# A change to a kernel

A Trainium2 kernel in raw Bass. Each change is traced through the code before it is run; then its result is given, and at the end why.

## The inputs

From the reference program:

~~~python
D_MODEL = 1024
BATCH = 1
SEQ = 256
DEPTH = 1
HEAD_DIM = 64
MOBA_HEADS = 8
MOBA_BLOCK = 256
MOBA_TOPK = 3
MOBA_Q_CHUNK = 16
SWA_Q_HEADS = 8
SWA_KV_HEADS = 2
SWA_WINDOW = 128
MEM_LEN = 256
XATTN_HEADS = 4
XATTN_HEAD_DIM = 128
N_GROUPS = 4
EXPERTS_PER_GROUP = 8
EXPERT_TOPK = 2
D_EXPERT = 256
RMS_EPS = 1e-6
NEG = -1e30
MOBA_WIDTH = MOBA_HEADS * HEAD_DIM
SWA_Q_WIDTH = SWA_Q_HEADS * HEAD_DIM
SWA_KV_WIDTH = SWA_KV_HEADS * HEAD_DIM
IN_SPLITS = (MOBA_WIDTH, MOBA_WIDTH, MOBA_WIDTH,
             SWA_Q_WIDTH, SWA_KV_WIDTH, SWA_KV_WIDTH,
             D_MODEL, D_MODEL)
IN_WIDTH = sum(IN_SPLITS)
kernel_name = "hybrid_moba_swa_gated_hiermoe"
_drawn_inputs = setup_inputs
def setup_inputs(seed: int = 0) -> dict:
    key = jax.random.key(seed)
    ks = jax.random.split(key, 24)
    L, D = DEPTH, D_MODEL
    f32 = jnp.float32
    nrm = lambda k, shape, fan_in: jax.random.normal(k, shape, f32) * (fan_in ** -0.5)
    gain = lambda k, shape: 1.0 + 0.02 * jax.random.normal(k, shape, f32)
    return {
        "x": jax.random.normal(ks[0], (BATCH, SEQ, D), f32),
        "mem": jax.random.normal(ks[1], (BATCH, MEM_LEN, D), f32),
        "mix_norm_g": gain(ks[2], (L, D)),
        "w_in": nrm(ks[3], (L, D, IN_WIDTH), D),
        "moba_out_w": nrm(ks[4], (L, MOBA_WIDTH, D), MOBA_WIDTH),
        "swa_out_w": nrm(ks[5], (L, SWA_Q_WIDTH, D), SWA_Q_WIDTH),
        "swa_sinks": 0.5 * jax.random.normal(ks[6], (L, SWA_Q_HEADS), f32),
        "mix_out_w": nrm(ks[7], (L, D, D), D),
        "xattn_norm_g": gain(ks[8], (L, D)),
        "mem_norm_g": gain(ks[9], (L, D)),
        "xattn_wq": nrm(ks[10], (L, D, XATTN_HEADS * XATTN_HEAD_DIM), D),
        "xattn_wkv": nrm(ks[11], (L, D, 2 * XATTN_HEADS * XATTN_HEAD_DIM), D),
        "xattn_wo": nrm(ks[12], (L, XATTN_HEADS * XATTN_HEAD_DIM, D), XATTN_HEADS * XATTN_HEAD_DIM),
        "ffn_norm_g": gain(ks[13], (L, D)),
        "router_group_w": nrm(ks[14], (L, D, N_GROUPS), D),
        "router_group_b": 0.01 * jax.random.normal(ks[15], (L, N_GROUPS), f32),
        "router_expert_w": nrm(ks[16], (L, D, N_GROUPS * EXPERTS_PER_GROUP), D),
        "router_expert_b": 0.01 * jax.random.normal(ks[17], (L, N_GROUPS * EXPERTS_PER_GROUP), f32),
        "expert_w_gate": nrm(ks[18], (L, N_GROUPS, EXPERTS_PER_GROUP, D, D_EXPERT), D),
        "expert_w_up": nrm(ks[19], (L, N_GROUPS, EXPERTS_PER_GROUP, D, D_EXPERT), D),
        "expert_w_down": nrm(ks[20], (L, N_GROUPS, EXPERTS_PER_GROUP, D_EXPERT, D), D_EXPERT),
        "final_norm_g": gain(ks[21], (D,)),
    }
def setup_inputs(seed=0):
    import zlib
    import numpy as np
    out = dict(_drawn_inputs(seed))
    spreads = {}
    factors = {'xattn_norm_g': 8.0,
     'mem_norm_g': 8.0,
     'router_group_b': 200.0,
     'router_expert_b': 42.488,
     'final_norm_g': 20.814,
     'ffn_norm_g': 8.0}
    for name, (base, spread) in spreads.items():
        noise = np.random.default_rng([zlib.crc32(name.encode()), seed]).standard_normal(out[name].shape)
        drawn = base * np.exp(spread * noise) if base else spread * noise
        out[name] = __import__('jax').numpy.asarray(drawn.astype(out[name].dtype))
    for name, factor in factors.items():
        out[name] = (out[name] * factor).astype(out[name].dtype)
    return out
~~~

## The kernel

This version passes the check below. Parts that the changes do not touch are left out, as marked.

~~~python
from contextlib import ExitStack
import concourse.bass as bass
from concourse import mybir
P = 128
class HalvesByK:
    def __init__(self, first, second, each):
        self.parts, self.each = (first, second), each
    def __getitem__(self, index):
        part, k = divmod(index[1], self.each)
        return self.parts[part][(index[0], k, *index[2:])]
def hybrid_layer(nc, x, mem, mix_norm_g, w_in, moba_out_w, swa_out_w, swa_sinks, mix_out_w, xattn_norm_g,
                 mem_norm_g, xattn_wq, xattn_wkv, xattn_wo, ffn_norm_g, router_group_w, router_group_b,
# ... lines 13 to 17 left out
    T, D = x.shape[1], x.shape[2]
    TT, KD = T // P, D // P
# ... lines 20 to 25 left out
    NE, FE = NG * EPG, expert_w_gate.shape[4]
    KF = FE // P
    WIN = 32
    QE = P // WIN
    QUADS = NE // QE
    ROUNDS = T // WIN
    EPS, NEG, BIG = 1e-6, -1e30, -3e38
    UNLISTED = 1000
    CW = 256
# ... lines 35 to 84 left out
    GU_CHUNKS, MOE_CHUNKS = KD, KD + KF * 2
    PAIR_CHUNKS = 2 * MOE_CHUNKS
    ROUND_PAIRS = QUADS // 2
    SLOTS = 24
    LAST_QUAD = 1
    def slot_of_chunk(i):
        return i % SLOTS
# ... lines 92 to 104 left out
    with ctx:
# ... lines 106 to 162 left out
        slots = [slot_pairs[s // 2][:, s % 2 * 2048:(s % 2 + 1) * 2048] for s in range(SLOTS)]
# ... lines 164 to 170 left out
        xg = sb("xg", [P, TT, D], F32, xn_at)
# ... lines 172 to 177 left out
        hidT = sb("hidT", [P, KF, P], F32, own + 2048)
        selwT = sb("selwT", [P, T], F32, own + 4096)
        sel = sb("sel", [P, TT, QE, WIN], F32, own + 5120)
# ... lines 181 to 187 left out
        fin_rows = sb("fin_rows", [P, TT, D], F32, slot_at[0])
        fin_half = sb("fin_half", [P, TT, 512], F32, slot_at[1])
        fin_g = sb("fin_g", [P, D], F32, slot_at[2])
        y1_last = sb("y1_last", [P, 512], F32, slot_at[3])
        g_row = sb("g_row", [1, D], F32, slot_at[4])
        ones_row = sb("ones_row", [1, P], F32, slot_at[5])
# ... lines 194 to 211 left out
        picked, both = small("picked", [P, TT, 2, NE], F32R), small("both", [P, TT, NE], F32R)
# ... lines 213 to 224 left out
        mean_sq = sb("mean_sq", [P, 4 + 1, TT, 2], F32)
        mean_eps, rnorm = (sb(n, [P, 4 + 1, TT], F32) for n in ("mean_eps", "rnorm"))
# ... lines 227 to 239 left out
        PJ, SC, PT, PO = ([ctx.enter_context(nc.psum_tensor(f"{n}{i}", [P, 512], F32)) for i in range(2)]
                          for n in ("proj", "score", "probt", "attno"))
        LOGIT, LISTED, COUNTS = SC[0], SC[1], PT[0]
        ACC = ((PO[0], PJ[1]), (PO[1], PT[1]))
        HID_T, SEL_T = PT[0][:, 0:KF * P], SC[1][:, 0:T]
        LAST_UP = PT[0][:, FE:2 * FE]
        LAST_Y1 = (SC[1][:, 0:CW], PT[0][:, 0:CW])
        NT_BANKS = (PT[0], PT[1], SC[0], SC[1])
        VA_BANKS, VX_BANKS, XT_BANKS = PO, PT, PJ
        MIX_BANKS = (PO, SC)
        MERGE_BANKS = ((PJ, PO), (PT, SC))
        MG_BANKS = (PJ[0], PJ[1], PT[0], SC[0])
        NT_BANKS3 = (SC[0], SC[1], PT[1])
        LAST_NT, LAST_XO = (PO[1], SC[1]), (PT[0], PJ[1])
        LOGITS_T = PJ[0]
        def sem(name):
            return ctx.enter_context(nc.semaphore(name))
        x_in = [sem(f"x_in{t}") for t in range(TT)]
        mem_in, first_gain_in, gain_in, small_in, wr_in, fin_in, gm_in = (
            sem(n) for n in ("mem_in", "first_gain_in", "gain_in", "small_in", "wr_in", "fin_in", "gm_in"))
        w_first_in, hi_part, lo_part = (sem(n) for n in ("w_first_in", "hi_part", "lo_part"))
        w_in_sem = [sem(f"w_loaded{i}") for i in range(NW)]
        moe_in = [sem(f"moe_loaded{i}") for i in range(SLOTS)]
        ends_in = [sem(f"first_and_last_loaded{c}") for c in range(MOE_CHUNKS)]
        LAST_LANDED = 48
        last_cols_in = sem("last_columns_loaded")
        c_ident, c_ones, c_misc, c_gain, c_sink = (
            sem(n) for n in ("c_ident", "c_ones", "c_misc", "c_gain", "c_sink"))
        c_gain_ps = sem("c_gain_ps")
        hi_done, lo_done, half_done, ev_act, ev_dve = (
            sem(n) for n in ("hi_done", "lo_done", "half_done", "ev_act", "ev_dve"))
        sq_done, ms_done, rs_done, xn_done, row_ps, row_set = (
            sem(n) for n in ("sq_done", "ms_done", "rs_done", "xn_done", "row_ps", "row_set"))
        nt_ps, nt_hi, nt_lo = (sem(n) for n in ("nt_ps", "nt_hi", "nt_lo"))
        s_ps, s_bias, s_max, s_exp, s_inv, s_norm, pt_ps, pt_sb, pv_ps, mix_hi, mix_lo = (
            sem(n) for n in ("s_ps", "s_bias", "s_max", "s_exp", "s_inv", "s_norm", "pt_ps", "pt_sb", "pv_ps",
                             "mix_hi", "mix_lo"))
        gate_tile_ps = sem("gate_tile_ps")
        sig_done, mg_part, mg_sum, mg_ps, mg_hi, mg_lo = (
            sem(n) for n in ("sig_done", "mg_part", "mg_sum", "mg_ps", "mg_hi", "mg_lo"))
        xscale_set = sem("xscale_set")
        xs_ps, xs_max, xs_exp, xs_inv, xs_norm, xpt_ps, xpt_act, xpt_dve, xpv_ps, ox_hi, ox_lo = (
            sem(n) for n in ("xs_ps", "xs_max", "xs_exp", "xs_inv", "xs_norm", "xpt_ps", "xpt_act", "xpt_dve",
                             "xpv_ps", "ox_hi", "ox_lo"))
        fin_g_ps, fin_g_set, ones_row_set = (sem(n) for n in ("fin_g_ps", "fin_g_set", "ones_row_set"))
        h3_act, h3_dve, r_ew, r_weight, r_posm, r_slots, w_step, logits_ps = (
            sem(n) for n in ("h3_act", "h3_dve", "r_ew", "r_weight", "r_posm", "r_slots", "w_step", "logits_ps"))
        r_step, r_top, r_exp, r_mask, pos_ps, trips_set = (
            sem(n) for n in ("r_step", "r_top", "r_exp", "r_mask", "pos_ps", "trips_set"))
        sel_made, gather_ps, moe_x_sb, selT_ps, selT_sb, chunk_used, silu_done, hid_done = (
            sem(n) for n in ("sel_made", "gather_ps", "moe_x_sb", "selT_ps", "selT_sb", "chunk_used",
                             "silu_done", "hid_done"))
        hidT_ps, hidT_sb, y_act, y_dve, y0_ps = (
            sem(n) for n in ("hidT_ps", "hidT_sb", "y_act", "y_dve", "y0_ps"))
        y1_ps, y1_sb_set = sem("y1_ps"), sem("y1_sb_set")
        vx_set = sem("vx_set")
        xo_tile_ps, logits_t_ps, logits_t_set = sem("xo_tile_ps"), sem("logits_t_ps"), sem("logits_t_set")
        vb_set = sem("vb_set")
        slots_moved = sem("slots_moved")
        xg_done, res_copied = sem("xg_done"), sem("res_copied")
        back_ps = [[sem(f"back_ps{t}{half}") for half in range(2)] for t in range(TT)]
        fin_xg, fin_act, fin_dve, out_done = (sem(n) for n in ("fin_xg", "fin_act", "fin_dve", "out_done"))
        block = ctx.enter_context(nc.Block())
        MEM_NORM, X2_NORM, X3_NORM, FINAL_NORM = 1, 2, 3, 4
        V1 = last["vx"]
        def sq_count(n, t):
            return 2 * n + t + 1 if n in (0, MEM_NORM) else 4 + 4 * (n - X2_NORM) + 3 + t
        STEPS = HEADS + 3
        FIRST_UNDER = 6
        XS_BANKS = (SC[0], SC[1], PO[0], PO[1])
# ... lines 310 to 316 left out
        def _(sp):
# ... lines 318 to 324 left out
            def load_whole(i, quad):
                s, c, e0 = slot_of_chunk(i), i % MOE_CHUNKS, quad * QE
                if c < GU_CHUNKS:
                    e, j = divmod(c, 2)
                    src = whole_v[j][:, bass.ds(e0 + e, 1), :]
                else:
                    src = whole_down_v[:, bass.ds(e0 + c - GU_CHUNKS, 1), :]
                sp.dma_start(slots[s][:].unsqueeze(1), src).then_inc(moe_in[s], 16)
            def load_gate_or_up(c, s, e0, arrived):
                kh, j, pair = c // QE, c // 2 % 2, c % 2
                dst = slots[s][:].rearrange("p (e n) -> p e n", e=2)
                for i in range(2):
                    e = e0 + 2 * pair + i
                    sp.dma_start(dst[:, i:i + 1], (wg_v, wu_v)[j][kh, :, e:e + 1, :]).then_inc(arrived, 16)
            def load_down_pair(c, s, e0, arrived):
                kt, pair = divmod(c - GU_CHUNKS, 2)
                dst = slots[s][:].rearrange("p (e d) -> p e d", e=2)
                for i in range(2):
                    e = e0 + 2 * pair + i
                    sp.dma_start(dst[:, i:i + 1], wd_v[kt, :, e:e + 1, :]).then_inc(arrived, 16)
            def load_first(i):
                if i >= MOE_CHUNKS:
                    load_whole(i, 1)
                elif i < GU_CHUNKS:
                    sp.dma_start(slots[i][:].rearrange("p (e n) -> p e n", e=QE), first_v[i % 2][i // 2, :, 0:QE, :])\
                        .then_inc(ends_in[i], 16)
                else:
                    load_down_pair(i, i, 0, ends_in[i])
            def load_last(c):
                s, e0 = slot_of_chunk(LAST_QUAD * MOE_CHUNKS + c), NE - QE
                if c < GU_CHUNKS:
                    load_gate_or_up(c, s, e0, ends_in[c])
                else:
                    half, kt = divmod(c - GU_CHUNKS, KF)
                    parts = 2 if c == MOE_CHUNKS - 1 else 1
                    width = 512 // parts
                    for i in range(parts):
                        col = half * 512 + i * width
                        dst = slots[s][:, i * QE * width:(i + 1) * QE * width].rearrange("p (e d) -> p e d", e=QE)
                        sp.dma_start(dst, wd_v[kt, :, e0:e0 + QE, col:col + width])\
                            .then_inc(last_cols_in if i else ends_in[c], 16)
# ... lines 366 to 424 left out
            more = sp.value_load(trips[0:1, 0:1], min_val=ROUND_PAIRS - 2, max_val=ROUND_PAIRS * ROUNDS - 2)
# ... lines 426 to 429 left out
            for c in range(MOE_CHUNKS):
                sp.wait_ge(chunk_used, more * PAIR_CHUNKS + user_before(3 * MOE_CHUNKS + c))
                load_last(c)
            sp.wait_ge(fin_act, 1)
            for t, half, scaled in ((0, 0, 1), (0, 1, 2), (1, 1, 3)):
                cols = slice(half * 512, (half + 1) * 512)
                sp.wait_ge(fin_dve, scaled)
                sp.dma_start(out[0, t * P:(t + 1) * P, cols], fin_rows[:, t, cols]).then_inc(out_done, 16)
            sp.wait_ge(out_done, 16 * 2 * TT)
        @block.gpsimd
        def _(pool):
# ... lines 441 to 471 left out
            def inverse_root(n):
                for t in range(TT):
                    pool.wait_ge(ms_done, 2 * n + t + 1)
# ... lines 475 to 504 left out
            for t in range(TT):
# ... lines 506 to 510 left out
                pool.tensor_tensor(wboth[:, t], wboth[:, t], wfirst[:, t], ALU.add).then_inc(r_weight, 1)
            inverse_root(FINAL_NORM)
        @block.scalar
        def _(act):
# ... lines 515 to 523 left out
            def squares(n, src, t, half, junk=xn):
                cols = slice(half * 512, (half + 1) * 512)
                act.activation(junk[:, t, cols], src, ACT.Square, scale=float(D) ** -0.5,
                               accum_out=mean_sq[:, n, t, half:half + 1]).then_inc(sq_done, 1)
            def whole_squares(n, rows, t):
                act.activation(xn[:, t], rows[:, t], ACT.Square, scale=float(D) ** -0.5,
                               accum_out=mean_sq[:, n, t, 0:1]).then_inc(sq_done, 1)
            def row_squares(n, rows, t, half):
                act.activation(PO[0][:], rows[:, t, half * 512:(half + 1) * 512], ACT.Square, scale=float(D) ** -0.5,
                               accum_out=mean_sq[:, n, t, half:half + 1]).then_inc(sq_done, 1)
                act.wait_ge(sq_done, 5 + 4 * (n - X2_NORM) + 2 * half + t)
            def unit_hi(n, hi, u):
                act.wait_ge(nt_ps, 4 * n + u + 1)
                for i in range(2):
                    k = 2 * u + i
                    op = act.activation(hi[:, k], NT_BANKS[u][:, i * T:(i + 1) * T], ACT.Copy,
                                        scale=gains[:, n, k:k + 1])
# ... lines 541 to 557 left out
            def evacuate_values():
                act.wait_ge(half_done, 2 * last["va"] + 2)
                for t in range(TT):
                    act.wait_ge(rs_done, t + 1)
                    act.activation(va[:, t], VA_BANKS[t][:], ACT.Copy, scale=rnorm[:, 0, t:t + 1]).then_inc(ev_act, 1)
            def exponentials(j):
                b = j % 2
                act.wait_ge(s_max, s_max_count(j))
                for tt in range(TT):
                    cols = slice(0, P) if tt == 0 else slice(P, SK)
                    for hh in range(2):
                        i = 2 * tt + hh
                        act.activation(scores[:, b, hh, cols], scores[:, b, hh, cols], ACT.Exp,
                                       bias=nmax[:, b, tt, hh:hh + 1], accum_out=rsum[:, b, i:i + 1]).then_inc(s_exp, 1)
# ... lines 572 to 599 left out
            for c in range(FIRST_UNDER):
# ... lines 601 to 607 left out
                if c == 0:
                    act.wait_ge(mem_in, 16)
                    act.wait_ge(sq_done, TT)
# ... lines 611 to 668 left out
            for half in range(2):
                for t in range(TT):
                    row_squares(X2_NORM, xres, t, half)
            step(at["qx"])
            step(last["qx"])
            def xexponentials(h):
                act.wait_ge(xs_max, 2 * h + 2)
                for tt in range(TT):
                    act.activation(xprob[:, h, tt], XS_BANKS[h][:, tt * T:(tt + 1) * T], ACT.Exp,
                                   scale=xscale[:, tt:tt + 1], bias=xnmax[:, h, tt:tt + 1],
                                   accum_out=xsum[:, h, tt:tt + 1]).then_inc(xs_exp, 1)
# ... lines 680 to 699 left out
            def h3_out(u):
                act.wait_ge(nt_ps, 4 * X3_NORM + u + 1)
# ... lines 702 to 705 left out
            for t in range(TT):
                row_squares(X3_NORM, xres, t, 0)
            h3_out(2)
            for t in range(TT):
                act.wait_ge(ev_dve, evac_count(NC - 1) + t)
                row_squares(X3_NORM, xres, t, 1)
            act.wait_ge(logits_t_ps, 1)
            act.activation(logits_t[:], LOGITS_T[:, 0:P], ACT.Copy).then_inc(logits_t_set, 1)
            for t in range(TT):
                act.wait_ge(rs_done, 2 * X3_NORM + t + 1)
                if t:
                    act.wait_ge(logits_ps, 1)
                for h in range(2):
# ... lines 719 to 721 left out
                    act.activation(dst, src, ACT.Copy, scale=rnorm[:, X3_NORM, t:t + 1]).then_inc(xg_done, 1)
            act.wait_ge(r_top, 2)
            for t in range(TT):
                act.activation(g_exp[:, t], g_log[:, t, 0:NG], ACT.Exp, bias=g_neg[:, t:t + 1],
                               accum_out=g_sum[:, t:t + 1]).then_inc(r_exp, 1)
            for t in range(TT):
                act.activation(e2[:, t:t + 1], e_top[:, t, 1:2], ACT.Exp, bias=e_neg[:, t:t + 1]).then_inc(r_exp, 1)
            def expert_quad(n, gate_chunks=GU_CHUNKS):
                act.wait_ge(chunk_used, n * MOE_CHUNKS + gate_chunks)
                act.activation(hid[:], PJ[0][:, 0:FE], ACT.Silu).then_inc(silu_done, 1)
                act.wait_ge(hidT_ps, n + 1)
                act.activation(hidT[:], HID_T.rearrange("p (k s) -> p k s", k=KF), ACT.Copy).then_inc(hidT_sb, 1)
                act.wait_ge(y0_ps, n + 1)
                act.activation(y0_sb[:], SC[0][:], ACT.Copy).then_inc(y_act, 1)
            expert_quad(0)
            act.wait_ge(trips_set, 1)
            more = act.value_load(trips[0:1, 0:1], min_val=ROUND_PAIRS - 2, max_val=ROUND_PAIRS * ROUNDS - 2)
            with act.Fori(0, more + 1) as turn:
                expert_quad(turn * 2 + 1)
                expert_quad(turn * 2 + 2)
            act.wait_ge(chunk_used, more * PAIR_CHUNKS + 3 * MOE_CHUNKS)
            act.dma_start(g_row[:], final_norm_g.rearrange("(a n) -> a n", a=1)).then_inc(fin_in, 16)
# ... lines 744 to 750 stand in the diff
                act.wait_ge(rs_done, 2 * FINAL_NORM + t + 1)
                cols = slice(0, 512 if t else CW)
                act.activation(fin_rows[:, t, cols], fin_half[:, t, cols], ACT.Copy,
                               scale=rnorm[:, FINAL_NORM, t:t + 1]).then_inc(fin_act, 1)
            act.wait_ge(fin_act, TT)
            act.dma_start(out[0, P:T, 0:512], fin_rows[:, 1, 0:512]).then_inc(out_done, 16)
        @block.vector
        def _(dve):
            def means(n, t):
                dve.wait_ge(sq_done, sq_count(n, t))
                dve.tensor_scalar(mean_eps[:, n, t:t + 1], mean_sq[:, n, t, 0:1], mean_sq[:, n, t, 1:2], EPS,
                                  ALU.add, ALU.add).then_inc(ms_done, 1)
            def normalise(n, src, tiles=range(TT)):
                for t in range(TT):
                    means(n, t)
# ... lines 766 to 782 left out
            def bias_and_max(j):
# ... lines 784 to 787 left out
                for hh in range(2):
                    h = 2 * (j % PAIRS) + hh
                    dve.scalar_tensor_tensor(out=scores[:, b, hh], in0=dist[:, int(swa)], scalar=2.0 ** -(h + 1),
                                             in1=SC[hh][:, 0:SK], op0=ALU.mult, op1=ALU.add).then_inc(s_bias, 1)
# ... lines 792 to 796 left out
                if swa:
# ... lines 798 to 803 left out
                    dve.tensor_tensor(sink_arg[:, b].rearrange("p (t h) -> p t h", t=2), nmax[:, b],
                                      sinks[:, h:h + 2].unsqueeze(1).broadcast_to([P, 2, 2]), ALU.add)\
                        .then_inc(s_max, 1)
            sunk = [0]
            def inverse_sums(j):
                b = j % 2
                dve.wait_ge(s_exp, s_exp_count(j))
                if j >= PAIRS:
                    dve.tensor_tensor(rsum[:, b], rsum[:, b], sink_exp[:, b], ALU.add).then_inc(c_sink, 1)
# ... lines 813 to 819 left out
            def evacuate(c):
                k, i, src = kinds[c], kinds[:c].count(kinds[c]), PJ[c % 2]
                if k == "gate":
                    if i % 2:
                        ab, m = divmod(i // 2, 2)
                        dve.wait_ge(rs_done, TT)
                        for t in range(TT):
                            dve.wait_ge(*((half_done, 2 * c + 2) if t else (gate_tile_ps, i // 2 + 1)))
                            dve.tensor_scalar(gates[:, t, ab, m * 512:(m + 1) * 512], PJ[1 - t][:], rnorm[:, 0, t:t + 1],
# ... lines 829 to 833 left out
                if k in ("qa", "qb"):
                    op = dve.scalar_tensor_tensor(out=(qa if k == "qa" else qb)[:, 2 * i:2 * i + 2], in0=two,
                                                  scalar=float(HD) ** -0.5, in1=rows, op0=ALU.mult, op1=ALU.mult)
                elif k == "ka":
                    op = dve.tensor_tensor(ka[:, 2 * i:2 * i + 2], two, rows, ALU.mult)
                else:
                    for g in range(2):
                        for half in range(2):
                            dve.tensor_tensor(kb2[half * HD:(half + 1) * HD, g], src[g * HD:(g + 1) * HD, 0:T],
# ... lines 843 to 861 left out
            for c in range(FIRST_UNDER):
                split_lo(2 * c + 2)
                if c == 0:
                    for t in range(TT):
                        means(0, t)
# ... lines 867 to 929 left out
            def add_residual(src, col):
                dst = xres[:, :, col:col + CW]
                dve.tensor_tensor(dst, dst, src[:].rearrange("p (t n) -> p t n", t=TT), ALU.add).then_inc(ev_dve, 1)
            def add_mixed(banks, col):
                for t in range(TT):
                    dst = xres[:, t, col:col + 512]
                    dve.tensor_tensor(dst, dst, banks[t][:], ALU.add).then_inc(ev_dve, 1)
# ... lines 937 to 999 left out
            for m in range(3):
                c, half = at["xo"] + m // 2, m % 2
                dve.wait_ge(half_done, 2 * c + half + 1)
                add_residual((PT if half else PJ)[c % 2], m * CW)
            dve.wait_ge(nt_ps, 4 * X3_NORM + 2)
            dve.tensor_copy(h3T[1][:], NT_BANKS3[1][:].rearrange("p (k q) -> p k q", k=2)).then_inc(h3_dve, 1)
            def last_h3_out(t):
                tokens = slice(t * P, (t + 1) * P)
                dve.wait_ge(nt_ps, 4 * X3_NORM + 4 + t)
                dve.tensor_copy(h3T[3][:, :, tokens], LAST_NT[t][:].rearrange("p (k q) -> p k q", k=2)[:, :, tokens])\
                    .then_inc(h3_dve, 1)
            for t in range(TT):
# ... lines 1012 to 1015 left out
                dst = xres[:, t, 3 * CW:]
                dve.tensor_tensor(dst, dst, LAST_XO[t][:, 0:CW], ALU.add).then_inc(ev_dve, 1)
            for t in range(TT):
                last_h3_out(t)
                means(X3_NORM, t)
# ... lines 1021 to 1031 left out
            dve.wait_ge(rs_done, 2 * (X3_NORM + 1))
            dve.wait_ge(logits_ps, 1)
            for t in range(TT):
                mark([t], dve.scalar_tensor_tensor(out=g_log[:, t, 0:NG], in0=LOGIT[:, t * 64:t * 64 + NG],
                                                   scalar=rnorm[:, X3_NORM, t:t + 1], in1=br_all[:, 0:NG],
                                                   op0=ALU.mult, op1=ALU.add))
# ... lines 1038 to 1040 left out
            for t in range(TT):
                dve.scalar_tensor_tensor(out=logit[:, t], in0=LOGIT[:, t * 64 + NG:t * 64 + NG + NE],
                                         scalar=rnorm[:, X3_NORM, t:t + 1], in1=br_all[:, NG:NG + NE],
                                         op0=ALU.mult, op1=ALU.add)
# ... lines 1045 to 1051 left out
            mark(both_tiles, dve.scalar_tensor_tensor(out=e_log[:],
                                                      in0=other[:].unsqueeze(3).broadcast_to([P, TT, NG, EPG]),
                                                      scalar=BIG, in1=logit[:].rearrange("p t (g e) -> p t g e", g=NG),
                                                      op0=ALU.mult, op1=ALU.add))
# ... lines 1056 to 1066 left out
            dve.tensor_tensor(both[:], picked[:, :, 0].bitcast(F32), picked[:, :, 1].bitcast(F32), ALU.add)\
# ... lines 1068 to 1072 left out
            dve.scalar_tensor_tensor(out=posm[:], in0=LISTED[:, 0:TT * NE].rearrange("p (t e) -> p t e", t=TT),
                                     scalar=float(UNLISTED), in1=both[:].bitcast(F32), op0=ALU.add, op1=ALU.mult)\
                .then_inc(r_posm, 1)
            dve.wait_ge(r_posm, 1)
            iota_s = iota_place[:].unsqueeze(1).unsqueeze(1).broadcast_to([P, TT, QE, WIN])
            def one_hots(experts):
                dve.tensor_tensor(sel[:], posm[:, :, experts].unsqueeze(3).broadcast_to([P, TT, QE, WIN]),
                                  iota_s, ALU.is_equal).then_inc(sel_made, 1)
            one_hots(slice(0, QE))
# ... lines 1082 to 1085 left out
            mark(both_tiles, dve.tensor_scalar(over[:, 0:ROUNDS - 1], iota_e[:, 1:ROUNDS], float(WIN), cmax[:],
                                               ALU.mult, ALU.is_lt))
            after(both_tiles)
            mark(both_tiles, dve.tensor_reduce(nover[:], over[:, 0:ROUNDS - 1], axis=AX.X, op=ALU.add))
            after(both_tiles)
            dve.tensor_scalar(trips[:], nover[:], float(ROUND_PAIRS), float(ROUND_PAIRS - 2), ALU.mult, ALU.add).then_inc(trips_set, 1)
            dve.wait_ge(r_exp, 2 * TT)
            mark(both_tiles, dve.scalar_tensor_tensor(out=den[:], in0=e2[:], scalar=1.0, in1=g_sum[:], op0=ALU.add,
# ... lines 1094 to 1099 left out
            dve.wait_ge(r_ew, 1)
            def expert_quad(n, experts, next_experts=None, up=PJ[0][:, FE:2 * FE]):
                for u in range(4):
                    pair = slice(u % 2 * 2, u % 2 * 2 + 2)
                    dve.wait_ge(gather_ps, n * 4 + u + 1)
                    dve.tensor_tensor(moe_x[:, pair],
                                      SC[u % 2][:, 0:2 * P].rearrange("p (k s) -> p k s", k=2),
                                      gains_moe[:, u // 2, pair].unsqueeze(2)
                                      .broadcast_to([P, 2, P]), ALU.mult).then_inc(moe_x_sb, 1)
                dve.wait_ge(r_weight, TT)
                dve.tensor_tensor(sel[:], sel[:], wboth[:, :, experts].unsqueeze(3)
                                  .broadcast_to([P, TT, QE, WIN]), ALU.mult).then_inc(sel_made, 1)
# ... lines 1112 to 1121 stand in the diff
                dve.wait_ge(selT_ps, n + 1)
                dve.tensor_copy(selwT[:], SEL_T).then_inc(selT_sb, 1)
# ... lines 1124 to 1129 stand in the diff
                        dve.tensor_tensor(fin_half[:, t], ACC[t][0][:], fin_g[:, 0:512], ALU.mult).then_inc(fin_xg, 1)
                    for i in range(2):
                        dve.wait_ge(y1_ps, i + 1)
                        dve.tensor_copy(y1_last[:, i * CW:(i + 1) * CW], LAST_Y1[i]).then_inc(y1_sb_set, 1)
                    return
                dve.wait_ge(chunk_used, n * MOE_CHUNKS + MOE_CHUNKS)
                dve.tensor_copy(y1_sb[:], SC[1][:]).then_inc(y_dve, 1)
            def experts_of(quad):
                return bass.ds(quad * QE, QE)
            expert_quad(0, experts_of(0), experts_of(1))
            dve.wait_ge(trips_set, 1)
            more = dve.value_load(trips[0:1, 0:1], min_val=ROUND_PAIRS - 2, max_val=ROUND_PAIRS * ROUNDS - 2)
            with dve.Fori(0, more + 1) as turn:
                quads = [(turn * 2 + i) % QUADS for i in range(1, 4)]
                for i in range(2):
                    expert_quad(turn * 2 + i + 1, experts_of(quads[i]), experts_of(quads[i + 1]))
            dve.memset(ones_row[:], 1.0).then_inc(ones_row_set, 1)
            expert_quad(more * 2 + 3, experts_of(QUADS - 1), up=LAST_UP)
            for t in range(TT):
                means(FINAL_NORM, t)
            dve.wait_ge(fin_xg, 1)
            for t in range(TT):
                dve.wait_ge(rs_done, 2 * FINAL_NORM + t + 1)
                if t == 0:
                    dve.tensor_scalar(fin_rows[:, 0, CW:512], fin_half[:, 0, CW:], rnorm[:, FINAL_NORM, 0:1], None,
                                      ALU.mult).then_inc(fin_dve, 1)
                dve.scalar_tensor_tensor(out=fin_rows[:, t, 512:], in0=ACC[t][1][:], scalar=rnorm[:, FINAL_NORM, t:t + 1],
                                         in1=fin_g[:, 512:], op0=ALU.mult, op1=ALU.mult).then_inc(fin_dve, 1)
        @block.tensor
        def _(pe):
            def transpose_unit(banks, src, u, t):
                for i in range(2):
                    k = 2 * u + i
                    op = pe.transpose(banks[u][:, i * T + t * P:i * T + (t + 1) * P], src[:, t, k * P:(k + 1) * P],
# ... lines 1164 to 1178 left out
            def product(ps, a, b, start, stop):
                pe.matmul(ps, a[0], b[0], start=start, stop=False, skip_group_check=True)
                pe.matmul(ps, a[0], b[1], start=False, stop=False, skip_group_check=True)
                return pe.matmul(ps, a[1], b[0], start=False, stop=stop, skip_group_check=True)
            def half_chunk(g, hi, lo, ready=None, before=0, tiles=1):
# ... lines 1184 to 1186 left out
                ps = PT[c % 2] if own and h else PJ[c % 2]
# ... lines 1188 to 1193 left out
                for k in range(HK):
                    if ready is not None and k % tiles == 0:
# ... lines 1196 to 1209 left out
            def wide_quarter(g, banks, hi, lo, ready=None):
# ... lines 1211 to 1213 left out
                if ready is not None:
# ... lines 1215 to 1226 left out
            def gate_quarter(g):
# ... lines 1228 to 1230 left out
                for t in range(TT):
                    if i == 0:
                        pe.wait_ge(ev_dve, evac_count(at["gate"] + 2 * p - 1) - 1 + t)
                    for k in range(2):
                        X = [v[:, 2 * i + k, t * P:(t + 1) * P] for v in (hT_hi, hT_lo)]
                        op = product(PJ[1 - t][:], X, W[k], i == 0 and k == 0, i == 3 and k == 1)
# ... lines 1237 to 1262 left out
            def pair_scores(j):
# ... lines 1264 to 1268 left out
                for tt in range(TT):
                    for hh in range(2):
                        rows = slice(hh * HD, (hh + 1) * HD)
                        keys = kb2[rows, (2 * i + hh) // 4] if swa else ka[rows, i]
                        if tt == 0:
                            op = pe.matmul(SC[hh][:, 0:P], q[rows, i, 0:P], keys[:, 0:P], start=True, stop=True)
# ... lines 1275 to 1428 left out
            def last_xo_tile(t):
                b = (X + 3) % NS
                for k in range(HK):
                    op = product(LAST_XO[t][:, 0:CW], [v[:, k, t * P:(t + 1) * P] for v in (oxT_hi, oxT_lo)],
# ... lines 1433 to 1441 left out
            def logits_pair(u):
                for i in range(2):
                    for t in range(TT):
                        op = pe.matmul(LOGITS_T[t * 64:t * 64 + NG + NE, 0:P], wrg[:, 2 * u + i],
                                       h3T[u][:, i, t * P:(t + 1) * P], start=u == 0 and i == 0, stop=u == 3 and i == 1,
                                       skip_group_check=True)
# ... lines 1448 to 1464 left out
            def copy_residual(t, half, cols=slice(0, 512)):
                return pe.matmul(ACC[t][half][:, cols], ident[:], xres[:, t, half * 512:(half + 1) * 512][:, cols],
                                 start=cols.start == 0, stop=True, skip_group_check=True)
            pe.wait_ge(sq_done, sq_count(X3_NORM, TT - 1))
            copy_residual(0, 0, slice(0, CW))
            pe.wait_ge(logits_t_set, 1)
            pe.transpose(LOGIT[:, 0:P], logits_t[:], ident[:]).then_inc(logits_ps, 1)
            copy_residual(0, 0, slice(CW, 512))
# ... lines 1473 to 1477 left out
            for i in range(2):
                pe.matmul(listed, below_r[:], picked[:, :, i], start=i == 0, stop=False, skip_group_check=True)
            for i in range(2):
                op = pe.matmul(LISTED[:, NE:2 * NE], ones_r[:], picked[:, 0, i], start=False, stop=i == 1,
                               skip_group_check=True)
# ... lines 1483 to 1487 left out
            def gather_pair(u):
                for k in range(2 * u, 2 * u + 2):
                    for t in range(TT):
                        op = pe.matmul(SC[u % 2][:, (k % 2) * P:(k % 2 + 1) * P], xg[:, t, k * P:(k + 1) * P],
                                       sel[:, t].rearrange("p e s -> p (e s)"), start=t == 0, stop=t == TT - 1)
                op.then_inc(gather_ps, 1)
            def gather(half):
                gather_pair(2 * half)
                gather_pair(2 * half + 1)
# ... lines 1497 to 1499 left out
            def gate_up_first():
                for c in range(GU_CHUNKS):
                    pair, j = divmod(c, 2)
                    pe.wait_ge(ends_in[c], 16)
# ... lines 1504 to 1507 left out
                        gather_pair(pair + 1)
                    w = slots[c][:].rearrange("p (e r f) -> p e r f", e=QE, r=FIRST_RUN)
                    for r in range(FIRST_RUN):
                        k = FIRST_RUN * pair + r
                        for e in range(QE):
                            op = pe.matmul(PJ[0][e * WIN:(e + 1) * WIN, j * FE:(j + 1) * FE],
                                           moe_x[:, k % 4, e * WIN:(e + 1) * WIN], w[:, e, r], start=c == 0 and r == 0,
                                           stop=k == KD - 1, skip_group_check=True)
                    op.then_inc(chunk_used, 1)
            def gate_up_by_columns(q, n, arrived, up):
                for kh in range(KH):
# ... lines 1519 to 1530 stand in the diff
                            k = kh * RUN + r
                            if k % 2 == 0:
                                pe.wait_ge(moe_x_sb, n * 4 + k // 2 + 1)
                            for e in range(QE):
                                s = slot_of_chunk(q * MOE_CHUNKS + kh * QE + 2 * j + e // 2)
                                w = slots[s][:].rearrange("p (e r f) -> p e r f", e=2, r=RUN)
                                op = pe.matmul((PJ[0][:, 0:FE], up)[j][e * WIN:(e + 1) * WIN],
                                               moe_x[:, k % 4, e * WIN:(e + 1) * WIN], w[:, e % 2, r],
                                               start=k == 0 and (j == 0 or q == LAST_QUAD), stop=k == KD - 1,
                                               skip_group_check=True)
                                if r == RUN - 1 and e % 2 == 1:
                                    op.then_inc(chunk_used, 1)
            def gate_up_whole(q, n, arrived):
                for c in range(GU_CHUNKS):
                    i = q * MOE_CHUNKS + c
                    pe.wait_ge(moe_in[slot_of_chunk(i)], arrived)
                for k in range(KD):
# ... lines 1548 to 1551 left out
                    for e in range(QE):
                        pair = slot_pairs[slot_of_chunk(q * MOE_CHUNKS + 2 * e) // 2]
                        op = pe.matmul(PJ[0][e * WIN:(e + 1) * WIN, :].rearrange("p (j f) -> p j f", j=2),
# ... lines 1555 to 1559 left out
            def transposes(n, hid_columns):
                pe.wait_ge(sel_made, n * 2 + 2)
                for t in range(TT):
                    op = pe.transpose(SEL_T[:, t * P:(t + 1) * P], sel[:, t].rearrange("p e s -> p (e s)"), ident[:])
                op.then_inc(selT_ps, 1)
                pe.wait_ge(hid_done, n + 1)
                for k in range(KF):
                    op = pe.transpose(HID_T[:, k * P:(k + 1) * P], hid_columns[:, k], ident[:])
                op.then_inc(hidT_ps, 1)
            hid_halves = hid[:].rearrange("p (k f) -> p k f", k=KF)
            hid_by_rows = hid[:].rearrange("p (f k) -> p k f", k=KF)
            def down_product(half, kt, e, weights):
                return pe.matmul(SC[half][e * WIN:(e + 1) * WIN, :], hidT[:, kt, e * WIN:(e + 1) * WIN], weights,
                                 start=kt == 0, stop=kt == KF - 1)
            def down_pairs(q, half, kt):
                for e in range(QE):
                    s = slot_of_chunk(q * MOE_CHUNKS + GU_CHUNKS + 2 * kt + e // 2)
                    col = (e % 2) * D + half * 512
                    op = down_product(half, kt, e, slots[s][:, col:col + 512])
                    if half == 1 and e % 2 == 1:
                        op.then_inc(chunk_used, 1)
                return op
            def down_whole(q, half, kt):
                for e in range(QE):
                    s = slot_of_chunk(q * MOE_CHUNKS + GU_CHUNKS + e)
                    col = kt * D + half * 512
                    op = down_product(half, kt, e, slots[s][:, col:col + 512])
# ... lines 1587 to 1600 stand in the diff
                    col = (i * QE + e) * CW if kt else e * 512 + i * CW
                    op = pe.matmul(LAST_Y1[i][e * WIN:(e + 1) * WIN], hidT[:, kt, e * WIN:(e + 1) * WIN],
# ... lines 1603 to 1610 stand in the diff
            def results(n):
                pe.wait_ge(y_act, n + 1)
                back_to_tokens(0, 0)
                back_to_tokens(1, 0)
                pe.wait_ge(y_dve, n + 1)
                for t in range(TT):
                    back_to_tokens(t, 1)
                pe.wait_ge(sel_made, n * 2 + 3)
                gather(0)
            def first_quad():
                gate_up_first()
                pe.wait_ge(trips_set, 1)
                more = pe.value_load(trips[0:1, 0:1], min_val=ROUND_PAIRS - 2, max_val=ROUND_PAIRS * ROUNDS - 2)
                transposes(0, hid_halves)
                pe.wait_ge(hidT_sb, 1)
                for c in range(GU_CHUNKS, GU_CHUNKS + 2):
                    pe.wait_ge(ends_in[c], 32)
                down_pairs(0, 0, 0)
                pe.wait_ge(selT_sb, 1)
                down_pairs(0, 1, 0)
                for c in range(GU_CHUNKS + 2, MOE_CHUNKS):
                    pe.wait_ge(ends_in[c], 32)
                down_pairs(0, 0, 1).then_inc(y0_ps, 1)
                down_pairs(0, 1, 1)
                results(0)
                return more
            def whole_quad(q, n, arrived):
                gate_up_whole(q, n, arrived)
                transposes(n, hid_by_rows)
                pe.wait_ge(hidT_sb, n + 1)
                for c in range(GU_CHUNKS, MOE_CHUNKS):
                    i = q * MOE_CHUNKS + c
                    pe.wait_ge(moe_in[slot_of_chunk(i)], arrived)
                down_whole(q, 0, 0)
                pe.wait_ge(selT_sb, n + 1)
                down_whole(q, 1, 0)
                down_whole(q, 0, 1).then_inc(y0_ps, 1)
                down_whole(q, 1, 1)
# ... lines 1649 to 1659 stand in the diff
                pe.wait_ge(ends_in[GU_CHUNKS + KF], LAST_LANDED)
                down_last_columns(0, 0)
# ... lines 1662 to 1674 stand in the diff
                whole_quad(0, turn * 2 + 2, turn * 16 + 16)
            last_quad(more * 2 + 3)
_INS = ["x", "mem", "mix_norm_g", "w_in", "moba_out_w", "swa_out_w", "swa_sinks", "mix_out_w", "xattn_norm_g",
        "mem_norm_g", "xattn_wq", "xattn_wkv", "xattn_wo", "ffn_norm_g", "router_group_w", "router_group_b",
        "router_expert_w", "router_expert_b", "expert_w_gate", "expert_w_up", "expert_w_down", "final_norm_g"]
_OUTS = [((1, 256, 1024), "float32")]
def kernel(**inputs):
    import numpy as _np
    import concourse.bacc as _bacc
    from concourse import mybir as _mybir
    from concourse.bass_utils import run_bass_kernel_spmd as _run
# ... lines 1686 to 1691 left out
    for i, (shape, dtype) in enumerate(_OUTS):
# ... lines 1693 to 1698 left out
~~~

## The check

Each version is built for the chip and then run in the instruction-level simulator with its race detector on. The run must end, and the outputs must be finite and agree with the reference within bounds. A version can fail by a data race, a semaphore race, a deadlock, NaN or inf, wrong values, a read of memory that it has not written, or a refusal by the build. The simulator fills memory that was never written with NaN and refuses most reads of bytes that still belong to an earlier tile. The race detector takes semaphore waits and drains, with what follows from them, as order. Queue order serves between TensorE's matmuls and transposes, except in the row-tile case below; on another engine it does not order a compute instruction's write after an earlier compute instruction's read, whatever the distance. It also counts as data races, when nothing orders them, two engines on one PSUM bank and 32-partition quadrant, reads included; two matmuls from different row tiles of one tiling mode into one bank and quadrant; and two Pool instructions in which different Q7 cores both read or both write the same 16 partitions, the cores being counted from each operand's start partition. A wait on an engine's compute instruction covers its earlier compute instructions. Most reads of SBUF or PSUM bytes last written under another tensor's name are refused, padding included.

## Change 1, to the kernel above

~~~diff
--- before.py
+++ after.py
@@ -744,7 +744,7 @@
             expert_quad(more * 2 + 3, GU_CHUNKS - 2)
             for half in range(2):
                 for t in range(TT):
-                    act.wait_ge(back_ps[t][half], more * 2 + 4)
+                    act.wait_ge(back_ps[t][half], more * 2 + 4 + half)
                     squares(FINAL_NORM, ACC[t][half][:], t, half, fin_rows)
             for t in range(TT):
                 act.wait_ge(fin_xg, t + 1)
@@ -1112,10 +1112,6 @@
                 dve.tensor_scalar(posm[:, :, experts], posm[:, :, experts], -float(WIN), None, ALU.add)\
                     .then_inc(slots_moved, 1)
                 dve.wait_ge(slots_moved, n + 1)
-                if next_experts is None:
-                    for h in range(2):
-                        dve.wait_ge(fin_g_ps, h + 1)
-                        dve.tensor_copy(fin_g[:, h * 512:(h + 1) * 512], SC[h][:]).then_inc(fin_g_set, 1)
                 dve.wait_ge(silu_done, n + 1)
                 dve.wait_ge(chunk_used, n * MOE_CHUNKS + GU_CHUNKS)
                 dve.tensor_tensor(hid[:], hid[:], up, ALU.mult).then_inc(hid_done, 1)
@@ -1124,6 +1120,9 @@
                 if next_experts is not None:
                     one_hots(next_experts)
                 if next_experts is None:
+                    for h, bank in enumerate((PJ[0], SC[1])):
+                        dve.wait_ge(fin_g_ps, h + 1)
+                        dve.tensor_copy(fin_g[:, h * 512:(h + 1) * 512], bank[:]).then_inc(fin_g_set, 1)
                     dve.wait_ge(fin_g_set, 2)
                     for t in range(TT):
                         dve.wait_ge(sq_done, sq_count(X3_NORM, TT - 1) + t + 1)
@@ -1519,12 +1518,6 @@
                     if kh == 1:
                         gather(1)
                     for j in range(2):
-                        if q == LAST_QUAD and kh and j:
-                            pe.wait_ge(fin_in, 16)
-                            pe.wait_ge(ones_row_set, 1)
-                            for h in range(2):
-                                pe.matmul(SC[h][:], ones_row[:], g_row[:, h * 512:(h + 1) * 512], start=True, stop=True)\
-                                    .then_inc(fin_g_ps, 1)
                         for pair in range(2):
                             pe.wait_ge(arrived[kh * QE + 2 * j + pair], LAST_LANDED)
                         for r in range(RUN):
@@ -1587,14 +1580,16 @@
                     if half == 1 and kt == KF - 1:
                         op.then_inc(chunk_used, 1)
                 return op
-            def down_first_columns():
-                for kt in range(KF):
-                    c = GU_CHUNKS + kt
-                    pe.wait_ge(ends_in[c], LAST_LANDED)
-                    w = slots[slot_of_chunk(LAST_QUAD * MOE_CHUNKS + c)]
-                    for e in range(QE):
-                        op = down_product(0, kt, e, w[:, e * 512:(e + 1) * 512])
+            def down_first_columns(kt):
+                c = GU_CHUNKS + kt
+                pe.wait_ge(ends_in[c], LAST_LANDED)
+                w = slots[slot_of_chunk(LAST_QUAD * MOE_CHUNKS + c)]
+                for e in range(QE):
+                    op = down_product(0, kt, e, w[:, e * 512:(e + 1) * 512])
                 return op
+            def spread_gains(bank, half):
+                pe.matmul(bank[:], ones_row[:], g_row[:, half * 512:(half + 1) * 512], start=True, stop=True)\
+                    .then_inc(fin_g_ps, 1)
             def down_last_columns(i, kt):
                 w = slots[slot_of_chunk(LAST_QUAD * MOE_CHUNKS + GU_CHUNKS + KF + kt)]
                 for e in range(QE):
@@ -1603,8 +1598,10 @@
                                    w[:, col:col + CW], start=kt == 0, stop=kt == KF - 1)
                 return op
             def back_last_columns(t, i):
-                return pe.matmul(ACC[t][1][:, i * CW:(i + 1) * CW], selwT[:, t * P:(t + 1) * P],
-                                 y1_last[:, i * CW:(i + 1) * CW], start=False, stop=True, skip_group_check=True)
+                pe.wait_ge(y1_sb_set, i + 1)
+                pe.matmul(ACC[t][1][:, i * CW:(i + 1) * CW], selwT[:, t * P:(t + 1) * P],
+                          y1_last[:, i * CW:(i + 1) * CW], start=False, stop=True, skip_group_check=True)\
+                    .then_inc(back_ps[t][1], 1)
             def back_to_tokens(t, half):
                 pe.matmul(ACC[t][half][:], selwT[:, t * P:(t + 1) * P], (y0_sb, y1_sb)[half][:], start=False,
                           stop=True, skip_group_check=True).then_inc(back_ps[t][half], 1)
@@ -1649,11 +1646,16 @@
                 results(n)
             def last_quad(n):
                 gate_up_by_columns(LAST_QUAD, n, ends_in, LAST_UP)
+                transposes(n, hid_halves)
+                pe.wait_ge(fin_in, 16)
+                pe.wait_ge(ones_row_set, 1)
+                spread_gains(PJ[0], 0)
+                pe.wait_ge(hidT_sb, n + 1)
+                down_first_columns(0)
+                pe.wait_ge(selT_sb, n + 1)
+                spread_gains(SC[1], 1)
+                down_first_columns(1).then_inc(y0_ps, 1)
                 pe.wait_ge(fin_g_set, 2)
-                transposes(n, hid_halves)
-                pe.wait_ge(hidT_sb, n + 1)
-                down_first_columns().then_inc(y0_ps, 1)
-                pe.wait_ge(selT_sb, n + 1)
                 pe.wait_ge(y_act, n + 1)
                 back_to_tokens(0, 0)
                 back_to_tokens(1, 0)
@@ -1662,13 +1664,12 @@
                 down_last_columns(1, 0)
                 pe.wait_ge(ends_in[MOE_CHUNKS - 1], LAST_LANDED)
                 down_last_columns(0, 1).then_inc(y1_ps, 1)
+                back_last_columns(0, 0)
                 pe.wait_ge(last_cols_in, 16)
                 down_last_columns(1, 1).then_inc(y1_ps, 1)
+                back_last_columns(1, 0)
                 for t in range(TT):
-                    for i in range(2):
-                        pe.wait_ge(y1_sb_set, i + 1)
-                        op = back_last_columns(t, i)
-                    op.then_inc(back_ps[t][1], 1)
+                    back_last_columns(t, 1)
             more = first_quad()
             with pe.Fori(0, more + 1) as turn:
                 whole_quad(1, turn * 2 + 1, turn * 16 + 16)
~~~

### Trace

1. The hunks in order.
 - ACT final squares: the wait on `back_ps[t][half]` gains `+ half`.
 - DVE: the `fin_g` copies leave the place before `hid`. They return after the `selwT` copy, reading `PJ[0]` and `SC[1]` instead of `SC[0]` and `SC[1]`.
 - PE `gate_up_by_columns`: the two gain matmuls and the `fin_in` and `ones_row_set` waits go.
 - PE helpers: `down_first_columns(kt)` does one kt; `spread_gains(bank, half)` is new.
 - `back_last_columns` waits and increments by itself.
 - `last_quad` is reordered, and its tail interleaves the back products with the down products.

2. Counting `back_ps`. Do the new thresholds match? `results(0)` gives 1 and the loop gives 2(more+1), so 2more+3 precede the last quad. `back_to_tokens(t, 0)` raises `back_ps[t][0]` to 2more+4, which ACT awaits with half = 0. For half 1, `back_last_columns(t, 0)` makes 2more+4 and `(t, 1)` makes 2more+5, which ACT awaits. With more = 2 the pairs are 8 and 9. Every increment is PE's, and matmuls complete in program order as the Trainium skill's TensorE page states, so the count means that both column halves of that token tile are in.

3. Removed gain matmuls inside the gate-up. What stood with them? `fin_in >= 16` and `ones_row_set >= 1` protected `g_row` and `ones_row`. In `last_quad` both waits come directly before `spread_gains(PJ[0], 0)`, and the second spread follows on the same queue. The ACT DMA fills `g_row` after `chunk_used` reaches more*24+36, before ACT's last `expert_quad`, so it depends on nothing in the last quad. `ones_row` is set by DVE before its last `expert_quad`. Both bytes are written under the names that are read.

4. `PJ[0]` as the target. Who still reads it? In the last quad it holds only the gate half, since `up=LAST_UP` lies in `PT[0][:, 256:512]`. ACT's Silu reads it after `chunk_used` n*12+6: two chunks each for (kh 0, j 0), (kh 0, j 1), (kh 1, j 0), so the gate sum is complete. DVE waits `silu_done` n+1 before `.then_inc(hid_done, 1)`, and PE waits `hid_done` inside `transposes`, ahead of the spread. Thus Silu has finished before the bank is overwritten. The start flag clears all of that bank's bits, but no residual is there: `ACC` uses PO[0], PJ[1], PO[1], PT[1].

5. `SC[1]` as the target. Two earlier uses matter. Gather pair u = 3 is read by DVE into `moe_x`, before the `sel` multiply whose `sel_made` n*2+2 PE awaits in `transposes`. This covers the removed `fin_g_set` wait in front of the transposes too, because the gains no longer occupy that bank at that time. Next, SEL_T in columns 0:256 is copied by `dve.tensor_copy(selwT[:], SEL_T).then_inc(selT_sb, 1)`, and PE has `selT_sb` n+1 before `spread_gains(SC[1], 1)`.

6. Does the later use of `SC[1]` collide with DVE's `fin_g` copy? `down_last_columns(0, 0)` writes `SC[1][:, 0:256]`. It comes after `pe.wait_ge(fin_g_set, 2)`; the second increment belongs to the copy from `SC[1]`. While that copy runs, PE is at most in `SC[0]` with `down_first_columns(1)`. During the copy from `PJ[0]`, PE touches SC[0] and SC[1] only. No shared bank.

7. `SC[0]` and the split down product. kt 0 starts in `SC[0]`, the spread in `SC[1]` comes between, and kt 1 adds in `SC[0]`. The PSUM page of the Trainium skill limits the zero region to the bank of the output, so the partial sum survives. Before that, `SC[0]` held gather pair 2, read by DVE ahead of `sel_made`. `hidT_sb` n+1 guards the weights' partner, and `ends_in` 48 for chunks 8 and 9 matches 32 from the first load plus 16 from the last. `y0_ps` is raised after kt 1, so ACT copies a whole sum.

8. Row tiles: the spread has K = 1 and its neighbours K = 128. In PJ[0] the gate matmuls are finished through `silu_done` and `hid_done`; in SC[1] the transposes are finished through `selT_sb`, and the next write waits for `fin_g_set`. No two row tiles meet in one bank. Operands are FP32 in SBUF with a [128, 512] output, exactly one bank; DVE reads one PSUM input per copy.

9. Deadlock at the new position. DVE copies `selwT` first, raising `selT_sb`, then waits for `fin_g_ps` 1 and 2. PE raises 1 without needing `selT_sb`, and 2 after it. ACT supplies `hidT_sb` from `hidT_ps`. PE then waits for `fin_g_set` 2, which DVE raises without more from PE. No cycle.

10. The tail. After `down_last_columns(0, 1)` raises `y1_ps` to 1, PE immediately waits for `y1_sb_set` 1, before `down_last_columns(1, 1)`. Can DVE reach its copy? It needs `sq_done` 13 and 14 (sq_count(X3_NORM, 1) = 12). ACT performs those half-0 squares on `back_ps[t][0]`, already raised by PE. DVE then does both `fin_half` products, sees `y1_ps` 1 and copies columns 0:256. PE continues, raises `y1_ps` to 2, runs (1, 0), then waits for 2 before (0, 1) and (1, 1). ACT's half-1 squares wait behind these, but DVE does not need them for `y1_last`.

11. Tail banks and sums. The first `y1_last` copy reads SC[1] while PE may write PT[0]; PE has passed its last SC[1] write. The second reads PT[0] while PE writes PJ[1] or PT[1]. Earlier readers of PT[0] are closed by `hid_done` and `hidT_sb`. ACT reads PJ[1] only at count 2more+5, after both columns; PE can then be in PT[1] alone. ACT's read of PT[1] likewise follows (1, 1). The products use start=False onto the residual, covering 0:256 and 256:512 once per t. All four (t, i) pairs occur, so values are unchanged.

12. `fin_g` storage. It is written in slot 2 later than before, after `hid`'s wait on `chunk_used`, while the last quad uses slots 12 to 23. Its readers follow DVE's own `fin_g_set >= 2`, halves 0 and 1 still receive `g_row` columns 0:512 and 512:1024. That closes the address and the content.

13. The forecast is a pass. The riskiest new access is `spread_gains(SC[1], 1)` over SEL_T followed by `down_last_columns(0, 0)` over the gains; `pe.wait_ge(selT_sb, n + 1)` and `pe.wait_ge(fin_g_set, 2)` close both sides. The early PE wait on `y1_sb_set` is met without any later PE work.

Verdict before the run: it passes the check (chance of passing: 91 in 100).

### Result

The version passed the check. It also gave the right result on a Trainium2 chip.

## Why change 1 passed

A near version failed with a data race:

~~~text
PsumBankConflict: PSUM bank conflict (core 0): PE WRITE(proj1) and the earlier Activation READ(proj1) both use PSUM bank 1, partitions 0-31, and nothing orders them: the earlier instruction is Activation instruction #242 and engine PE is only synchronized with Activation instructions through #241.
Prior Instruction I-1267 : ACT Activation wait:S[back_ps01]>=R[Activation_tmp_1256] out=[dt.float32@fin_rows_121_set+512:[[2048, 128], [1, 256]], dt.float32@mean_sq_157_set+17:[[20, 128], [1, 1]]] in=[dt.float32@proj1_set:[[512, 128], [1, 256]], 0, 0.03125, 0] func=ActivationFunctionType.Square  update:S[sq_done]++1
[cut]
~~~

From that version to this one (the hunks that bear on the fault; 2 others are left out):

~~~diff
--- before.py
+++ after.py
@@ -743,15 +743,8 @@
             act.dma_start(g_row[:], final_norm_g.rearrange("(a n) -> a n", a=1)).then_inc(fin_in, 16)
             expert_quad(more * 2 + 3, GU_CHUNKS - 2)
-            def last_squares(t, i, out):
-                act.wait_ge(back_ps[t][1], more * 2 + 4 + i)
-                act.activation(fin_rows[:, t, 512 + i * CW:512 + (i + 1) * CW], ACC[t][1][:, i * CW:(i + 1) * CW],
-                               ACT.Square, scale=float(D) ** -0.5, accum_out=out).then_inc(sq_done, 1)
-            for t in range(TT):
-                act.wait_ge(back_ps[t][0], more * 2 + 4)
-                squares(FINAL_NORM, ACC[t][0][:], t, 0, fin_rows)
-            for t in range(TT):
-                last_squares(t, 0, mean_sq[:, FINAL_NORM, t, 1:2])
-            for t in range(TT):
-                last_squares(t, 1, mean_sq[:, 0, t, 0:1])
+            for half in range(2):
+                for t in range(TT):
+                    act.wait_ge(back_ps[t][half], more * 2 + 4 + half)
+                    squares(FINAL_NORM, ACC[t][half][:], t, half, fin_rows)
             for t in range(TT):
                 act.wait_ge(fin_xg, t + 1)
~~~

The easiest break is in the tail. ACT squares `ACC[0][1]`, which is `PJ[1]` ("proj1"), while PE still has the second 256 columns of that bank to add. The new `back_last_columns` increments `back_ps[t][1]` once per column half, so the count reaches `more * 2 + 4` after the first half and `more * 2 + 5` after the second. `act.wait_ge(back_ps[t][half], more * 2 + 4 + half)` makes ACT's half-1 read wait for both.

The near version waited for `more * 2 + 4 + i` and read `ACC[t][1][:, i * CW:(i + 1) * CW]` at once. The message's ACT read has 256 columns of proj1, waits on `back_ps01`, and accumulates into `mean_sq` offset 17 = 4·4 + 0·2 + 1, so it is t = 0, i = 0. The unnamed PE write is likely `back_last_columns(0, 1)`: its `y1_sb_set` wait does not order it after that ACT read.

Disjoint columns do not help. The deciding rule is the check's, and the PSUM page of the Trainium skill gives the same one: two engines on one bank and 32-partition quadrant collide, whichever bytes they touch. The gain spreads in `PJ[0]` and `SC[1]` are closed by `hid_done` and `selT_sb`, and the next `SC[1]` write by `fin_g_set`.

The trace in hindsight. The forecast was right. Step 2 decided it, with step 11's remark that ACT reads `PJ[1]` only at count 2more+5; step 13 instead called the `SC[1]` spread riskiest.

Step 11 has two false phrases, both harmless. "while PE may write PT[0]": during the first `y1_last` copy PE is held at `y1_sb_set` 1, before `down_last_columns(1, 1)`. "PE writes PJ[1] or PT[1]": during the second copy only `back_last_columns(1, 0)` can run, in `PT[1]`; the next `PJ[1]` write waits for `y1_sb_set` 2.

Step 12 rests partly on the left-out lines that set `slot_at`. The pass settles that placement for the simulator, and the chip run also gave the right result.

To carry over. When an accumulation into one PSUM bank is split into column pieces that each raise a semaphore, check that another engine's reader waits for the last piece written to that bank and quadrant, not merely for the columns it reads, or that the next piece waits for that read.
